# A change to a kernel

A Trainium2 kernel in raw Bass for eight cores. Each change is traced through the code before it is run; then its result is given, and at the end why.

## The inputs

From the reference program:

~~~python
D_MODEL = 1024
BATCH = 8
SEQ = 2048
DEPTH = 4
DEC_BATCH = 32
DEC_SEQ = 64
PAST_LEN = 1024
CHUNK = 64
HEAD_DIM = 64
N_HEADS = 8
KV_HEADS = 2
GROUP = N_HEADS // KV_HEADS
WINDOW = 128
WIN_CHUNKS = WINDOW // CHUNK
ATTN_WIDTH = N_HEADS * HEAD_DIM
KV_WIDTH = KV_HEADS * HEAD_DIM
CONV_DIM = 256
CONV_W = 3
MEM_HEADS = 4
MEM_WIDTH = MEM_HEADS * HEAD_DIM
N_MEM = 256
MIX_WIDTH = ATTN_WIDTH + CONV_DIM + MEM_WIDTH
SPLIT_IDX = [ATTN_WIDTH, ATTN_WIDTH + KV_WIDTH, ATTN_WIDTH + 2 * KV_WIDTH,
             ATTN_WIDTH + 2 * KV_WIDTH + CONV_DIM, ATTN_WIDTH + 2 * KV_WIDTH + 2 * CONV_DIM,
             ATTN_WIDTH + 2 * KV_WIDTH + 3 * CONV_DIM]
IN_WIDTH = ATTN_WIDTH + 2 * KV_WIDTH + 3 * CONV_DIM + MEM_WIDTH
D_FF = ((8 * D_MODEL // 3 + 255) // 256) * 256
EPS = 1e-6
ATTN_SCALE = HEAD_DIM ** -0.5
NEG = -1e30
kernel_name = "hymba_swa_sink_shortconv_memxattn_stream"
def setup_inputs(seed: int = 0) -> dict:
    key = jax.random.key(seed)
    ks = jax.random.split(key, 24)
    f32 = jnp.float32
    nrm = lambda k, shape, scale: jax.random.normal(k, shape, f32) * scale
    gain = lambda k, shape: 1.0 + 0.05 * jax.random.normal(k, shape, f32)
    win_rows = min(WINDOW, PAST_LEN)
    return {
        "x_prompt": nrm(ks[0], (BATCH, SEQ, D_MODEL), 1.0),
        "x_sample": nrm(ks[1], (DEC_BATCH, DEC_SEQ, D_MODEL), 1.0),
        "mem_prompt": nrm(ks[2], (BATCH, N_MEM, D_MODEL), 1.0),
        "cache_win_k": nrm(ks[3], (DEPTH, DEC_BATCH, win_rows, KV_HEADS, HEAD_DIM), 1.0),
        "cache_win_v": nrm(ks[4], (DEPTH, DEC_BATCH, win_rows, KV_HEADS, HEAD_DIM), 1.0),
        "cache_conv": nrm(ks[5], (DEPTH, DEC_BATCH, CONV_W - 1, CONV_DIM), 1.0),
        "cache_mem_k": nrm(ks[6], (DEPTH, DEC_BATCH, N_MEM, MEM_HEADS, HEAD_DIM), 1.0),
        "cache_mem_v": nrm(ks[7], (DEPTH, DEC_BATCH, N_MEM, MEM_HEADS, HEAD_DIM), 1.0),
        "attn_norm_g": gain(ks[8], (DEPTH, D_MODEL)),
        "w_in": nrm(ks[9], (DEPTH, D_MODEL, IN_WIDTH), D_MODEL ** -0.5),
        "q_norm_g": gain(ks[10], (DEPTH, HEAD_DIM)),
        "k_norm_g": gain(ks[11], (DEPTH, HEAD_DIM)),
        "sinks": nrm(ks[12], (DEPTH, N_HEADS), 0.5),
        "conv_w": nrm(ks[13], (DEPTH, CONV_W, CONV_DIM), CONV_W ** -0.5),
        "mem_norm_g": gain(ks[14], (DEPTH, D_MODEL)),
        "w_mem_kv": nrm(ks[15], (DEPTH, D_MODEL, 2 * MEM_WIDTH), D_MODEL ** -0.5),
        "mq_norm_g": gain(ks[16], (DEPTH, HEAD_DIM)),
        "mk_norm_g": gain(ks[17], (DEPTH, HEAD_DIM)),
        "out_norm_g": gain(ks[18], (DEPTH, MIX_WIDTH)),
        "w_out": nrm(ks[19], (DEPTH, MIX_WIDTH, D_MODEL), MIX_WIDTH ** -0.5),
        "ffn_norm_g": gain(ks[20], (DEPTH, D_MODEL)),
        "w_gate_up": nrm(ks[21], (DEPTH, D_MODEL, 2 * D_FF), D_MODEL ** -0.5),
        "w_down": nrm(ks[22], (DEPTH, D_FF, D_MODEL), D_FF ** -0.5),
    }
~~~

## The kernel

This version passes the check below. Parts that the changes do not touch are left out, as marked.

~~~python
import numpy as np
from contextlib import ExitStack
import concourse.bass as bass
import concourse.mybir as mybir
from concourse.bass_utils import run_bass_kernel_spmd
F32 = mybir.dt.float32
BF16 = mybir.dt.bfloat16
AF = mybir.ActivationFunctionType
ALU = mybir.AluOpType
DEPTH = 4
D = 1024
NCORES = 8
NG = 4
T = 576
TP = 512
# ... lines 16 to 21 left out
ORDER = [(2 * h + i, l) for h in range(2) for l in range(DEPTH) for i in range(2)]
NS = len(ORDER)
LAST = NS - 1
XBUF = [[0, 1, 2, 3], [4, 5, 6, 7], [8, 9, 0, 1], [2, 3, 4, 5]]
ITEMS = ["w0", "m0", "w1", "w2", "w3", "ws", "m1", "ms"]
NI = len(ITEMS)
BEFORE = [next((t for t in range(s) if ORDER[t] == (ORDER[s][0] - 1, ORDER[s][1])), -1) for s in range(NS)]
# ... lines 29 to 43 left out
    def mark(self, *key):
        self.n += self.by
        self.value[key] = self.n
        return self.sem, self.by
    def at(self, *key):
        return self.sem, self.value.get(key, 0)
# ... lines 50 to 52 left out
    def wait_ge(self, sem, value):
        if self.e is not None and self.seen.get(sem.name, 0) < value:
            self.seen[sem.name] = value
            self.e.wait_ge(sem, value)
class Nothing:
    def then_inc(self, sem, by):
        return self
    def wait_ge(self, sem, value):
        return self
    def matmul(self, *a, **k):
        return self
    def activation(self, **k):
        return self
    def tensor_tensor(self, **k):
        return self
# ... lines 68 to 73 left out
    def memset(self, *a):
        return self
# ... lines 76 to 79 left out
def build_program():
    nc = bass.Bass("TRN2", target_bir_lowering=False)
    L = DEPTH
# ... lines 83 to 86 left out
    xT_in = din("xT", [NG, 4, 128, 2 * T])
# ... lines 88 to 96 left out
    yT = dout("yT", [NG, 4, 128, 2 * T])
# ... lines 98 to 118 left out
    with ExitStack() as es:
        def sb(name, shape, dt):
            return es.enter_context(nc.sbuf_tensor(name, shape, dt))
        def signal(name, by=1):
            return Signal(es.enter_context(nc.semaphore(name)), by)
        xp = [sb("x%d" % i, [128, 2, T], F32) for i in range(10)]
        xa = sb("xa", [128, 8, T], BF16)
        mx = sb("mx", [128, 8, T], BF16)
        uq = sb("uq", [128, 8, T], BF16)
        kf = sb("kf", [128, T], F32)
        kh = sb("kh", [128, T], BF16)
# ... lines 130 to 133 left out
        a_f = sb("a_f", [128, 4, T], F32)
        pb = sb("pb", [128, 2, T + 2], F32)
        yb = sb("yb", [128, 2, T], F32)
        psm = sb("psm", [128, 2, 4], F32)
        sq = [sb("sq%d" % i, [128, 2, T], F32) for i in range(2)]
        sqs = [sb("sqs%d" % i, [128, T], BF16) for i in range(2)]
        sqh = sb("sqh0", [128, T], BF16)
        rs = [sb("rs%d" % i, [128, T], F32) for i in range(4)]
        pT = [sb("pT%d" % i, [128, 2, 512], BF16) for i in range(4)]
        pTs = [sb("pTs%d" % i, [128, 512], BF16) for i in range(2)]
        den = [sb("den%d" % i, [128, 512], F32) for i in range(2)]
# ... lines 145 to 152 left out
        esink = sb("esink", [128, L * 4], F32)
# ... lines 154 to 158 left out
        wb = [sb("w%d" % i, [128, 2048], BF16) for i in range(NW)]
        mrstd = sb("mrstd", [128, 256], F32)
        act = sb("act", [128, NJ, T], BF16)
        xs = [xa[:].rearrange("p a t -> p (a t)").bitcast(F32)[:, 2 * T * i:2 * T * i + 2 * T].rearrange("p (a t) -> p a t", a=2)
              for i in range(2)]
        ps = [es.enter_context(nc.psum_tensor("ps%d" % i, [128, 1024], F32)) for i in range(4)]
        mm_in, mm_hn, mm_sc, mm_pv = signal("mm_in"), signal("mm_hn"), signal("mm_sc"), signal("mm_pv")
        mm_ns, mm_out, mm_up, mm_dn, mm_mem = signal("mm_ns"), signal("mm_out"), signal("mm_up"), signal("mm_dn"), signal("mm_mem")
        a_uq, a_sqh, a_ln, a_rs, a_v = signal("a_uq"), signal("a_sqh"), signal("a_ln"), signal("a_rs"), signal("a_v")
        a_sq, a_exp, a_dln, a_den, a_silu = signal("a_sq"), signal("a_exp"), signal("a_dln"), signal("a_den"), signal("a_silu")
        a_mem, a_sink, a_cb, a_lift = signal("a_mem"), signal("a_sink"), signal("a_cb"), signal("a_lift")
# ... lines 170 to 176 stand in the diff
        ld_mvc = [signal("ld_mvc%d" % i, 16) for i in range(4)]
        ld_m = [signal("ld_m%d" % i, 16) for i in range(4)]
        st_g, st_p = [signal("st_g%d" % i, 16) for i in range(4)], [signal("st_p%d" % i, 16) for i in range(2)]
        st_y, st_m, st_d = [signal("st_y%d" % i, 16) for i in range(4)], [signal("st_m%d" % i, 16) for i in range(4)], signal("st_d", 16)
# ... lines 181 to 187 stand in the diff
        def gcol(l, j, n=1):
            return gtab[:, l * GL + j: l * GL + j + n]
        def xc(g, c):
            return xp[XBUF[g][c // 2]][:, c % 2, :]
        def xpair(g, i):
            return xp[XBUF[g][i]]
        def mc(c):
            return xp[8 + c // 4][:, c // 2 % 2, 256 * (c % 2):256 * (c % 2) + 256]
        def mpair(i):
            return xp[8 + i // 2][:, i % 2, 0:512]
        def u2(u, n=H):
            return halves(ps[u][:], n)
        def vones(i, h):
            return vall[:, i, h:h + 2, :].rearrange("p b n -> p (b n)")
        def memn(l):
            if l == 0:
                return [act[:, c, 0:256] for c in range(8)]
            w = wb[place["memn", l] % NW]
            return [w[:, 256 * c:256 * c + 256] for c in range(8)]
        mst = [den[i // 2][:, 256 * (i % 2):256 * (i % 2) + 256] for i in range(4)]
        mrs = [pT[i][:].rearrange("p a b -> p (a b)").bitcast(F32)[:, 0:256] for i in range(2)]
        def x_ready(s, i):
            g, l = ORDER[s]
            return ld_x[XBUF[g][i]].at(g) if l == 0 else v_x.at("dn", s - 2, 2 * i + 1, 1)
        def place_of(k, h=None):
            item, lo = ITEMS[k], slice(0, 128) if h is None else slice(64 * h, 64 * h + 64)
            if item == "ms":
# ... lines 215 to 223 stand in the diff
                return v.rearrange("p (c t) -> p c t", c=2)
            return v if item[0] == "m" else v.rearrange("p (a t) -> p a t", a=4)
        def emptied(n):
            kind, a, *b = tiles[n]
            if kind == "in":
                return mm_in.at(a, {0: "q1", 1: "q3", 2: "v", 6: "m1", 4: "cc1", 5: "cx1", 3: "cb1"}[b[0]])
            if kind == "out":
                return mm_out.at(a, 2 * b[0] + 1, 1) if a == LAST else mm_out.at(a, 2 * b[0] + 1)
            if kind == "up":
                return mm_up.at(a, b[0], 1)
            if kind == "dn":
                return mm_dn.at(a, b[0], 1, b[1])
            return mm_mem.at(a, "k1" if b == [7] else "v1")
        def tensor_program(e):
            w = Waits(e)
            free = {}
            def tile(*key, k=8):
                n = place[key]
                width = WD.shape[-1] if key[0] == "dn" else 2048
                w.wait_ge(*ld_w[n % NW].at(n))
                return wb[n % NW][:, 0:width].rearrange("p (k n) -> p k n", k=k)
            def bank(u):
                for b in (u, (u, 0), (u, 1)):
                    if b in free:
                        for sem, value in free[b] if isinstance(free[b], list) else [free[b]]:
                            w.wait_ge(sem, value)
            def half_product(u, b, wv, co, src, si, chunk=None):
                for kc in range(8):
                    if chunk is not None:
                        w.wait_ge(*chunk(kc))
                    m = e.matmul(ps[u][:, 512 * b:512 * b + H], wv[:, kc, co:co + 128], src[:, kc, H * si:H * si + H], start=kc == 0,
# ... lines 255 to 259 left out
            def sums(u, ones, src, sem, by, first=True, last=True):
                for si in range(2):
                    m = e.matmul(ps[u][:, 512 * si:512 * si + H], ones[:], src[:, H * si:H * si + H], start=first, stop=last)
                m.then_inc(sem, by)
            def inputs(s):
                g, l = ORDER[s]
                cols = {"q0": (0, 0), "q1": (0, 128), "q2": (1, 0), "q3": (1, 128), "k": (2, 0), "v": (2, 128), "m0": (6, 0),
                        "m1": (6, 128), "cc0": (4, 0), "cc1": (4, 128), "cx0": (5, 0), "cx1": (5, 128), "cb0": (3, 0), "cb1": (3, 128)}
                for name in INPUTS:
# ... lines 269 to 285 left out
                    if name == "v":
                        for tt in range(5):
                            t0 = 128 * tt if tt < 4 else 448
                            o = ps[u][:, 128 * tt:128 * tt + 128]
# ... lines 290 to 298 left out
            def memory(l, ua, ub):
# ... lines 300 to 302 left out
                for c in range(2):
                    for kc in range(8):
                        w.wait_ge(*v_mem.at(l, "n", kc))
                        m = e.matmul(ps[ua][:, 512 * c:512 * c + 256], wv[:, kc, 128 * c:128 * c + 128], mn[kc], start=kc == 0, stop=kc == 7)
# ... lines 307 to 310 left out
                for kt in range(2):
                    for kc in range(8):
                        m = e.matmul(ps[ub][:, 512 * kt:512 * kt + 256], mn[kc][:, 128 * kt:128 * kt + 128], wv[:, kc, :], start=kc == 0,
# ... lines 314 to 317 left out
                for c in range(2):
                    w.wait_ge(*a_mem.at(l, "q%d" % c))
                    e.matmul(ps[ua][:, 512 * c:512 * c + 256], bd64[:], sqs[c][:, 0:256], start=True, stop=True).then_inc(
                        *mm_mem.mark(l, "s%d" % c))
                free[ua] = a_mem.at(l, "l1")
            def scores(s, k):
                g, l = ORDER[s]
                item = ITEMS[k]
# ... lines 326 to 331 left out
                w.wait_ge(*v_car.at(BEFORE[s]))
                if item[0] == "w" and item != "ws":
                    p = int(item[1])
                    qc = 128 * p
                    for kd in range(0 if 4 * g + p > 0 else 1, 2):
                        for h in range(2):
                            lo = slice(64 * h, 64 * h + 64)
                            if kd:
                                keys = kh[lo, qc:qc + 128]
                            elif p:
                                keys = kh[lo, qc - 128:qc]
                            else:
                                keys = kcar[l][lo, :]
                            m = e.matmul(ps[us[h]][:, 512 * kd:512 * kd + 512], keys, uq[lo, 0:4, qc:qc + 128], start=True, stop=True,
                                         tile_position=(64 * h, 0))
                elif item == "ws":
                    w.wait_ge(*ld_c["kcT"].at(s))
                    for kd in range(2):
                        for h in range(2):
                            lo = slice(64 * h, 64 * h + 64)
                            keys = kh[lo, 448:576] if kd else kcT[lo, :]
                            m = e.matmul(ps[us[h]][:, 256 * kd:256 * kd + 256], keys, uq[lo, 0:4, TP:T], start=True, stop=True,
                                         tile_position=(64 * h, 0))
                elif item == "ms":
                    w.wait_ge(*v_uq.at(s, "m1"))
                    w.wait_ge(*ld_c["mkcT"].at(s))
                    for c in range(2):
                        for kt in range(2):
                            for h in range(2):
                                lo = slice(64 * h, 64 * h + 64)
                                m = e.matmul(ps[us[h]][:, 128 * c + 64 * kt:128 * c + 64 * kt + 64], mkcT[lo, c, 128 * kt:128 * kt + 128],
                                             uq[lo, 4 + c, TP:T], start=True, stop=True, tile_position=(64 * h, 0))
                else:
                    c = int(item[1])
                    w.wait_ge(*v_uq.at(s, "m%d" % c))
                    w.wait_ge(*v_mem.at(l, "k%d" % c))
                    for kt in range(2):
                        for h in range(2):
                            lo = slice(64 * h, 64 * h + 64)
                            m = e.matmul(ps[us[h]][:, 512 * kt:512 * kt + 512], mkh[l][lo, c, 128 * kt:128 * kt + 128], uq[lo, 4 + c, 0:TP],
                                         start=True, stop=True, tile_position=(64 * h, 0))
                m.then_inc(*mm_sc.mark(s, k))
                free[us[0]] = a_exp.at(s, k, 0)
                free[us[1]] = a_exp.at(s, k, 1)
            def values(s, k):
                g, l = ORDER[s]
                item = ITEMS[k]
                u = 3
# ... lines 380 to 386 stand in the diff
                        for kd in range(2):
                            m = e.matmul(ps[u][:, 512 * h:512 * h + 256], vones(4 if kd else 9, h), pTs[h][:, 256 * kd:256 * kd + 256],
                                         start=kd == 0, stop=kd == 1)
                        m.then_inc(*mm_pv.mark(s, k, h))
                elif item == "ms":
                    for i in range(4):
                        w.wait_ge(*ld_mvc[i].at(s))
                    for h in range(2):
                        for c in range(2):
                            for kt in range(2):
                                m = e.matmul(ps[u][:, 512 * h + 64 * c:512 * h + 64 * c + 64], vones(26 + 2 * kt + c, h),
                                             pp[h][:, 0, 128 * c + 64 * kt:128 * c + 64 * kt + 64], start=kt == 0, stop=kt == 1)
                        m.then_inc(*mm_pv.mark(s, k, h))
                elif item[0] == "m":
                    c = int(item[1])
                    w.wait_ge(*v_mem.at(l, "v1"))
                    for h in range(2):
                        for kt in range(2):
                            m = e.matmul(ps[u][:, 512 * h:512 * h + 512], vones(10 + 4 * l + 2 * kt + c, h), pp[h][:, kt, :], start=kt == 0,
                                         stop=kt == 1)
                        m.then_inc(*mm_pv.mark(s, k, h))
# ... lines 408 to 419 stand in the diff
                for c in range(8):
                    for si in range(2):
                        for k in range(NJ):
                            if k % 11 == 0:
                                wv = tile("dn", s, c, k // 11, k=11)
                            if k == 0:
                                bank((0, si))
                            if c == 0 and si == 0:
                                w.wait_ge(*v_act.at(s, k))
                            m = e.matmul(ps[0][:, 512 * si:512 * si + H], wv[:, k % 11, :], act[:, k, H * si:H * si + H], start=k == 0,
                                         stop=k == NJ - 1)
# ... lines 431 to 435 left out
            def attention(s):
# ... lines 437 to 447 left out
                for k in range(NI):
                    if k + 1 < NI:
                        scores(s, k + 1)
                    values(s, k)
                    fill(FILL[2 + k])
                    if k == NI - 2:
# ... lines 454 to 457 left out
                        sums(1, ones512, sqs[0], *mm_ns.mark(s, "a1"), first=False)
# ... lines 459 to 488 left out
            def last_sums(si):
                w.wait_ge(*v_sqs.at(LAST, "h", si))
                bank((3, 1))
                e.matmul(ps[3][:, 512:512 + H], ones1024[:], sqs[0][:, H * si:H * si + H], start=True, stop=True).then_inc(
# ... lines 493 to 508 left out
            def xsums(s):
# ... lines 510 to 513 left out
                sums(1, ones1024, sqs[1], *mm_ns.mark(s, "x1"), first=False)
# ... lines 515 to 523 left out
            def tokens():
                for i in range(4):
                    w.wait_ge(*a_mem.at("t", i))
                    for j in range(2):
                        m = e.matmul(ps[1][:, 0:256], ones1024[:], sqs[i % 2][:, 256 * j:256 * j + 256], start=i + j == 0, stop=i + j == 4)
# ... lines 529 to 545 left out
        def scalar_program(e):
# ... lines 547 to 564 left out
            def head(s, name, before=None):
# ... lines 566 to 568 left out
                if name[0] != "c":
                    if before is not None:
                        w.wait_ge(*mm_hn.at(s, before))
# ... lines 572 to 576 left out
            def inputs(s):
                sums = [name[1:] for name in INPUTS if name[0] == "."]
                for n, name in enumerate(INPUTS):
# ... lines 580 to 583 left out
                    elif name[0] == ".":
                        head_norm(s, name[1:])
                    elif name == "k":
# ... lines 587 to 589 left out
                    elif name == "v":
                        u = bank_of["v"]
                        w.wait_ge(*mm_in.at(s, "v"))
                        if s:
                            w.wait_ge(*v_car.at(s - 1))
                        e.activation(out=vtok[:, 0:4], in_=ps[u][:, 0:512].rearrange("p (t h n) -> p t h n", t=4, h=2), func=AF.Copy)
                        e.activation(out=vtok[64:128, 4], in_=ps[u][64:128, 512:640].rearrange("p (t n) -> p t n", t=2),
                                     func=AF.Copy).then_inc(*a_v.mark(s))
                    elif name in ("cb0", "cb1"):
                        w.wait_ge(*mm_in.at(s, name))
                        e.activation(out=halves(a_f[:, int(name[2]), :]), in_=u2(bank_of[name]), func=AF.Copy).then_inc(*a_cb.mark(s, name))
                    elif name not in ("cx0", "cx1"):
# ... lines 602 to 604 left out
                    if n == H3 and s:
                        w.wait_ge(*v_add.at(s - 1, "h2"))
                        square(sq[0][:], xpair(ORDER[s - 1][0], 3)[:], s - 1, "h3")
                    if name == "cx1" and s == 0:
                        memory(0, 1, 2)
            def memory(l, ua, ub):
                for c in range(2):
                    w.wait_ge(*mm_mem.at(l, "k%d" % c))
                    if l:
                        w.wait_ge(*v_at.at(2 * l - 1, NI - 1))
                    e.activation(out=mst[c], in_=ps[ua][:, 512 * c:512 * c + 256], func=AF.Copy).then_inc(*a_mem.mark(l, "k%d" % c))
# ... lines 616 to 619 left out
                for kt in range(2):
                    w.wait_ge(*mm_mem.at(l, "v%d" % kt))
                    e.activation(out=mst[2 + kt], in_=ps[ub][:, 512 * kt:512 * kt + 256], func=AF.Copy).then_inc(*a_mem.mark(l, "v%d" % kt))
                for c in range(2):
                    w.wait_ge(*mm_mem.at(l, "s%d" % c))
                    e.activation(out=mrs[c], in_=ps[ua][:, 512 * c:512 * c + 256], func=AF.Ln, bias=EPS).then_inc(*a_mem.mark(l, "l%d" % c))
# ... lines 626 to 628 left out
            def exps(s, k):
                g, l = ORDER[s]
                item = ITEMS[k]
                w.wait_ge(*mm_sc.at(s, k))
                for h in range(2):
                    u, p = 1 + h, pT[2 * (k % 2) + h]
                    if item == "ws":
                        e.activation(out=pTs[h][:, 0:256], in_=ps[u][:, 0:256], func=AF.Exp, scale=0.125)
                        m = e.activation(out=pTs[h][64:128, 256:512], in_=ps[u][64:128, 256:512], func=AF.Exp, scale=0.125)
                    else:
                        if k > 1:
                            w.wait_ge(*mm_pv.at(s, k - 2, h))
                        if item == "ms":
                            m = e.activation(out=p[:, 0, 0:256], in_=ps[u][:, 0:256], func=AF.Exp, scale=0.125)
                        else:
                            k0 = 1 if k == 0 and g == 0 else 0
                            m = e.activation(out=p[:, k0:2, :], in_=u2(u, 512)[:, k0:2, :], func=AF.Exp, scale=0.125)
                    m.then_inc(*a_exp.mark(s, k, h))
            def weigh(s, k):
                item = ITEMS[k]
                n = {"ms": 128, "ws": 256}.get(item, 512)
                d = den[k % 2]
                if item[0] == "m":
                    if k > 1:
                        w.wait_ge(*v_at.at(s, k - 2))
                    for h in range(2):
                        w.wait_ge(*mm_pv.at(s, k, h))
                        m = e.activation(out=d[64 * h:64 * h + 64, 0:n], in_=ps[3][64 - 64 * h:128 - 64 * h, 512 * h:512 * h + n],
# ... lines 657 to 663 stand in the diff
                    m = e.activation(out=d[:, 0:n], in_=d[:, 0:n], func=AF.Ln)
                m.then_inc(*a_dln.mark(s, k))
                w.wait_ge(*a_dln.at(s, k))
                e.activation(out=d[:, 0:n], in_=d[:, 0:n], func=AF.Exp, scale=-1.0).then_inc(*a_den.mark(s, k))
            def xsquare(s, i):
                w.wait_ge(*x_ready(s, i))
                w.wait_ge(*mm_in.at(s - 1, "cb1"))
                if i > 1:
                    w.wait_ge(*v_add.at(s, "x%d" % (i - 1)))
                square(xs[1 if i == 0 else 0], xpair(ORDER[s][0], i)[:], s, "x%d" % i)
            def hsquare(s, i):
# ... lines 675 to 677 left out
                elif i == 1:
# ... lines 679 to 681 left out
                square(sq[1 if i == 0 else 0][:], xpair(ORDER[s][0], i)[:], s, "h%d" % i)
            def attention(s):
                more = s < LAST
# ... lines 685 to 690 left out
                for k in range(NI):
                    if k + 1 < NI:
                        exps(s, k + 1)
                    if k == NI - 1:
# ... lines 695 to 698 left out
                    if k == NI - 2:
                        w.wait_ge(*v_at.at(s, ITEMS.index("ws")))
                        w.wait_ge(*v_sqs.at(s, "conv"))
                        square(sq[1][:], a_f[:, 0:2, :], s, "a0")
                        w.wait_ge(*v_add.at(s - 1, "h3"))
                        square(sq[0][:], a_f[:, 2:4, :], s, "a1")
                    if SQ_FIRST:
                        weigh(s, k)
                    if k in XSQUARE and more:
                        xsquare(s + 1, XSQUARE.index(k))
                w.wait_ge(*v_at.at(s, NI - 1))
                w.wait_ge(*v_sqs.at(s, "a0"))
                square(sq[1][:], pb[:, :, 0:T], s, "mem")
                if more:
# ... lines 713 to 729 left out
            def last_norm():
# ... lines 731 to 735 left out
                for si in range(2):
                    t = slice(H * si, H * si + H)
                    for i in range(4):
                        w.wait_ge(*v_x.at("out", s, 2 * i + 1, si))
                        e.activation(out=squares4[i][:, :, t], in_=xpair(ORDER[s][0], i)[:, :, t], func=AF.Square).then_inc(
                            *a_sq.mark(s, "h%d" % i, si))
                    w.wait_ge(*mm_ns.at(s, "h", si))
                    e.activation(out=r[:, t], in_=ps[3][:, 512:512 + H], func=AF.Ln, bias=EPS).then_inc(*a_ln.mark(s, "h", si))
                    w.wait_ge(*a_ln.at(s, "h", si))
                    e.activation(out=r[:, t], in_=r[:, t], func=AF.Exp, scale=-0.5).then_inc(*a_rs.mark(s, "h", si))
            w.wait_ge(*ld_g.at())
            for l in range(L):
                m = e.activation(out=esink[:, 4 * l:4 * l + 4], in_=gcol(l, 42, 4), func=AF.Exp)
# ... lines 749 to 753 left out
            for i in range(4):
                w.wait_ge(*ld_m[i].at())
# ... lines 756 to 759 left out
            e.activation(out=mrstd[:], in_=ps[1][:, 0:256], func=AF.Ln, bias=EPS).then_inc(*a_mem.mark("tl"))
# ... lines 761 to 771 left out
        def vector_program(e):
# ... lines 773 to 778 left out
            def fold(src, o, *key):
                e.tensor_tensor(out=sqs[o][:], in0=src[:, 0, :], in1=src[:, 1, :], op=ALU.add).then_inc(*v_sqs.mark(*key))
            def gather(two, *key):
                e.tensor_tensor(out=two[1][:], in0=two[1][:], in1=two[0][:], op=ALU.add).then_inc(*v_add.mark(*key))
            def head_scale(s, name):
                l = ORDER[s][1]
# ... lines 785 to 787 left out
            def inputs(s):
                g, l = ORDER[s]
                for n, name in enumerate(INPUTS):
# ... lines 791 to 794 left out
                    elif name in ("cx0", "cx1"):
# ... lines 796 to 798 left out
                    elif name == "k":
# ... lines 800 to 804 left out
                    elif name == ".k":
                        keys(s)
                        hscale(s - 1, 6, 7)
                    elif name == "v":
                        u = bank_of["v"]
                        w.wait_ge(*a_v.at(s))
                        if g == NG - 1:
                            w.wait_ge(*st_g[3].at(s - 2))
                            e.tensor_copy(out=stg[0][:], in_=ps[u][:, 384:512]).then_inc(*v_stg.mark(s, "vp"))
                        w.wait_ge(*st_g[1].at(s - 1))
                        e.tensor_copy(out=stg[1][64:128, :], in_=ps[u][64:128, 512:640]).then_inc(*v_stg.mark(s, "v"))
                        hscale(s - 1, 2, 6)
                    elif name == "cb0":
# ... lines 818 to 828 left out
            def convolution(s, part):
                if part == 0:
                    borders(s)
                elif part < 3:
                    taps(s, part - 1)
                elif part == 3:
                    tails(s)
                else:
                    c = part - 4
                    w.wait_ge(*a_cb.at(s, "cb%d" % c))
                    w.wait_ge(*v_cnv.at(s, c, 5))
                    e.tensor_tensor(out=yb[:, c, :], in0=a_f[:, c, :], in1=yb[:, c, :], op=ALU.mult).then_inc(*v_cb.mark(s, "cb%d" % c))
            def hscale(s, c0, c1):
                if s < 0:
                    return
                g, l = ORDER[s]
# ... lines 845 to 848 left out
            def products(s, c):
                w.wait_ge(*mm_in.at(s, "cx%d" % c))
                w.wait_ge(*a_uq.at(s, "cc%d" % c))
                e.tensor_tensor(out=halves(pb[:, c, 2:2 + T]), in0=u2(bank_of["cx%d" % c]), in1=halves(uq[:, 6 + c, :]),
                                op=ALU.mult).then_inc(*v_pb.mark(s, "cx%d" % c))
            def borders(s):
                g, l = ORDER[s]
                if g == 0:
                    e.memset(pb[:, :, 0:2], 0.0)
                else:
                    w.wait_ge(*v_ptl.at(BEFORE[s], "car"))
                    e.tensor_copy(out=pb[:, :, 0:2], in_=pcar[l][:])
                w.wait_ge(*ld_cv.at())
                e.tensor_copy(out=psm[:, :, 0:2], in_=cv[:, 16 * l:16 * l + 16].rearrange("p (c s r) -> p c s r", c=2, s=4)[:, :, g, :])
                w.wait_ge(*v_pb.at(s, "cx1"))
                e.tensor_copy(out=psm[:, :, 2:4], in_=pb[:, :, 2 + TP:4 + TP]).then_inc(*v_cnv.mark(s, "psm"))
            def taps(s, c):
                l = ORDER[s][1]
                col = [gcol(l, 36 + 2 * r + c) for r in range(3)]
                w.wait_ge(*v_cnv.at(s, "psm"))
                e.tensor_scalar(out=yb[:, c, :], in0=pb[:, c, 0:T], scalar1=col[0], scalar2=None, op0=ALU.mult).then_inc(*v_cnv.mark(s, c, 0))
                for r in (1, 2):
                    w.wait_ge(*v_cnv.at(s, c, r - 1))
                    e.scalar_tensor_tensor(out=yb[:, c, :], in0=pb[:, c, r:r + T], scalar=col[r], in1=yb[:, c, :], op0=ALU.mult,
                                           op1=ALU.add).then_inc(*v_cnv.mark(s, c, r))
            def tails(s):
                g, l = ORDER[s]
                for r in range(3):
                    for c in range(2):
                        col = gcol(l, 36 + 2 * r + c)
                        w.wait_ge(*v_cnv.at(s, c, 2 + r))
                        y = yb[:, c, TP:TP + 2]
                        if r == 0:
                            m = e.tensor_scalar(out=y, in0=psm[:, c, 0:2], scalar1=col, scalar2=None, op0=ALU.mult)
                        else:
                            m = e.scalar_tensor_tensor(out=y, in0=psm[:, c, r:r + 2], scalar=col, in1=y, op0=ALU.mult, op1=ALU.add)
                        m.then_inc(*v_cnv.mark(s, c, 3 + r))
                w.wait_ge(*st_p[0].at(s - 1))
                e.tensor_copy(out=ptl[0][:], in_=pb[:, :, T:T + 2]).then_inc(*v_ptl.mark(s, 0))
                if g == NG - 1:
                    w.wait_ge(*st_p[1].at(s - 2))
                    e.tensor_copy(out=ptl[1][:], in_=pb[:, :, TP:TP + 2]).then_inc(*v_ptl.mark(s, 1))
                else:
                    e.tensor_copy(out=pcar[l][:], in_=pb[:, :, TP:TP + 2]).then_inc(*v_ptl.mark(s, "car"))
            def keys(s):
                g, l = ORDER[s]
# ... lines 895 to 897 left out
                if g == NG - 1:
                    scale(kf[:, 384:TP], kf[:, 384:TP], gcol(l, 33), r[:, 384:TP], *v_stg.mark(s, "kp"))
                scale(kf[:, TP:T], kf[:, TP:T], gcol(l, 33), r[:, TP:T], *v_stg.mark(s, "k"))
            def memory_tokens(l):
# ... lines 902 to 904 left out
                    w.wait_ge(*a_mem.at("tr"))
                for c, mn in enumerate(memn(l)):
                    scale(mn, mc(c), gcol(l, 16 + c), mrstd[:], *v_mem.mark(l, "n", c))
            def memory(l):
                for c in range(2):
                    w.wait_ge(*a_mem.at(l, "r%d" % c))
                    scale(mst[c], mst[c], gcol(l, 35), mrs[c], *v_mem.mark(l, "f%d" % c))
                for c in range(2):
                    w.wait_ge(*v_mem.at(l, "f%d" % c))
                    e.tensor_copy(out=mkh[l][:, c, :], in_=mst[c]).then_inc(*v_mem.mark(l, "k%d" % c))
                for kt in range(2):
# ... lines 916 to 929 stand in the diff
                if k < 2 and s in (0, *(t + 1 for t in MEMSTEP)):
                    for i in range(4):
# ... lines 932 to 941 stand in the diff
                    w.wait_ge(*mm_pv.at(s, k, h))
                    m = e.tensor_copy(out=place_of(k, h), in_=raw_values(k, h))
                m.then_inc(*v_lift.mark(s, k))
            def divide(s, k):
                item = ITEMS[k]
                n = {"ms": 128, "ws": 256}.get(item, 512)
# ... lines 948 to 955 stand in the diff
                e.tensor_tensor(out=o, in0=o, in1=d, op=ALU.mult).then_inc(*v_at.mark(s, k))
            def out_scale(s, name, c0, c1):
                l = ORDER[s][1]
                r = rsb(s, name)
                src, m0 = {"a": (a_f, 0), "conv": (yb, 4), "mem": (pb, 6)}[name]
                for c in range(c0, c1):
                    scale(mx[:, m0 + c, :], src[:, c, 0:T], gcol(l, 24 + m0 + c), r[:], *v_mx.mark(s, name, c))
            def xadd(s, i):
                c, si = i // 2, i % 2
                o = xc(ORDER[s][0], c)[:, H * si:H * si + H]
                w.wait_ge(*mm_dn.at(s, c, si, 1))
                w.wait_ge(*(v_x.at("out", s, c, 1) if s == LAST else v_x.at("out", s, c)))
                e.tensor_tensor(out=o, in0=ps[0][:, 512 * si:512 * si + H], in1=o, op=ALU.add).then_inc(*v_x.mark("dn", s, c, si))
            def attention(s):
                g, l = ORDER[s]
                due = [0]
                def xadds(upto):
                    while s and due[0] < min(upto, 16):
                        xadd(s - 1, due[0])
                        due[0] += 1
                more = s < LAST
# ... lines 977 to 983 stand in the diff
                        denominators(s, k)
# ... lines 985 to 992 stand in the diff
                    if k == CONV:
                        w.wait_ge(*mm_up.at(s - 1, NJ - 1, 1))
                        out_scale(s, "conv", 0, 2)
                    if k == NI - 2:
                        w.wait_ge(*a_sq.at(s, "a0"))
                        w.wait_ge(*mm_ns.at(s, "x1"))
                        fold(sq[1], 1, s, "a0")
                        w.wait_ge(*a_sq.at(s, "a1"))
                        w.wait_ge(*mm_ns.at(s, "conv"))
                        fold(sq[0], 0, s, "a1")
                    if k == NI - 2 and more:
# ... lines 1004 to 1011 left out
                if g < NG - 1:
                    e.tensor_copy(out=kcar[l][:], in_=kh[:, 384:512])
                    e.tensor_copy(out=vcar[l], in_=vtok[:, 3]).then_inc(*v_car.mark(s))
                if more:
# ... lines 1016 to 1020 left out
                if more:
# ... lines 1022 to 1036 left out
            def xscale(s, c0, c1):
                g, l = ORDER[s]
# ... lines 1039 to 1043 left out
            def hadd(s, c):
                g, l = ORDER[s]
# ... lines 1046 to 1048 left out
                e.tensor_tensor(out=o, in0=u2(TURN[c % 4]), in1=o, op=ALU.add).then_inc(*v_x.mark("out", s, c))
            def outputs(s):
                more = s < LAST
                if more:
# ... lines 1053 to 1056 left out
                for c in range(3, 7):
                    if more:
# ... lines 1059 to 1066 left out
            def last_outputs():
                s = LAST
                g, l = ORDER[s]
                for si in range(2):
# ... lines 1071 to 1079 left out
                    t = slice(H * si, H * si + H)
                    e.tensor_tensor(out=sqs[0][:, t], in0=sq[1][:, 0, t], in1=sq[1][:, 1, t], op=ALU.add).then_inc(*v_sqs.mark(s, "h", si))
                last_scale(1, 0, 8)
            def last_hadd(c, si):
                b = (8 * si + c) % 7
                o = xc(ORDER[LAST][0], c)[:, H * si:H * si + H]
                w.wait_ge(*mm_out.at(LAST, c, si))
                w.wait_ge(*x_ready(LAST, c // 2))
                e.tensor_tensor(out=o, in0=ps[b // 2][:, 512 * (b % 2):512 * (b % 2) + H], in1=o, op=ALU.add).then_inc(
                    *v_x.mark("out", LAST, c, si))
            def last_gather(i, si):
                t = slice(H * si, H * si + H)
# ... lines 1092 to 1095 left out
                e.tensor_tensor(out=sq[1][:, :, t], in0=sq[1][:, :, t], in1=squares4[i][:, :, t], op=ALU.add).then_inc(
                    *v_add.mark(LAST, "h%d" % i, si))
            def last_scale(si, c0, c1):
                g, l = ORDER[LAST]
                t = slice(H * si, H * si + H)
# ... lines 1101 to 1125 left out
            w.wait_ge(*ld_g.at())
# ... lines 1127 to 1146 left out
        def gpsimd_program(e):
            w = Waits(e)
            for n, key in enumerate(tiles):
# ... lines 1150 to 1153 left out
                src = WD[ORDER[key[1]][1], key[3], key[2]] if key[0] == "dn" else WA[
                    key[1] if key[0] == "mem" else ORDER[key[1]][1], key[2] + {"in": 0, "mem": 0, "out": 9, "up": 13}[key[0]]]
                if n >= NW:
                    w.wait_ge(*emptied(n - NW))
                if n == 0:
                    w.wait_ge(*ld_x[XBUF[0][2]].at(0))
                e.dma_start(out=wb[n % NW][:, 0:src.shape[-1]], in_=src).then_inc(*ld_w[n % NW].mark(n))
        def caches(e, w, s):
            g, l = ORDER[s]
            w.wait_ge(*mm_pv.at(s - 1, NI - 1, 1))
            e.dma_start(out=kcT[:], in_=kcT_in[l, g]).then_inc(*ld_c["kcT"].mark(s))
            e.dma_start(out=vc, in_=vc_in[l, g].rearrange("p (h n) -> p h n", h=2)).then_inc(*ld_c["vc"].mark(s))
            e.dma_start(out=mkcT[:], in_=mkcT_in[l, g].rearrange("(c p) k -> p c k", p=128)).then_inc(*ld_c["mkcT"].mark(s))
            for i in range(4):
                kt, c = i // 2, i % 2
                e.dma_start(out=mvc[:, i], in_=mvc_in[l, g, 128 * kt:128 * kt + 128, 128 * c:128 * c + 128].rearrange(
                    "p (h n) -> p h n", h=2)).then_inc(*ld_mvc[i].mark(s))
        def sync_program(e):
            w = Waits(e)
            def load_x(g, i):
                b = XBUF[g][i]
                e.dma_start(out=xp[b][:], in_=xT_in[g, i]).then_inc(*ld_x[b].mark(g))
            def heads_out(s):
                g, l = ORDER[s]
                w.wait_ge(*v_stg.at(s, "k"))
                e.dma_start(out=o_ks[l, g, :, 64:128], in_=kf[:, TP:T]).then_inc(*st_g[0].mark(s))
                if g == NG - 1:
                    w.wait_ge(*v_stg.at(s, "kp"))
                    e.dma_start(out=o_kp[l], in_=kf[:, 384:TP]).then_inc(*st_g[2].mark(s))
                w.wait_ge(*v_ptl.at(s, 0))
                e.dma_start(out=o_cs[l, :, :, g, :], in_=ptl[0][:]).then_inc(*st_p[0].mark(s))
                if g == NG - 1:
                    w.wait_ge(*v_ptl.at(s, 1))
# ... lines 1187 to 1191 left out
            def memory_out(l):
                for c in range(2):
                    w.wait_ge(*v_mem.at(l, "f%d" % c))
# ... lines 1195 to 1198 left out
            def store_y(s):
                g = ORDER[s][0]
                if g == 0:
                    w.wait_ge(*v_mem.at(DEPTH - 1, "n", 7))
# ... lines 1203 to 1208 left out
                for i in range(4):
                    if s == LAST and i == 3:
                        for c, t0, t1, si in ((0, 0, T, 1), (1, 0, H, 0), (1, H, T, 1)):
                            w.wait_ge(*v_x.at("dn", s, 6 + c, si))
                            e.dma_start(out=yT[g, 3, :, T * c + t0:T * c + t1], in_=xpair(g, 3)[:, c, t0:t1]).then_inc(*st_y[3].mark(g, c, si))
# ... lines 1214 to 1220 left out
            e.dma_start(out=gtab[:], in_=gtab_in).then_inc(*ld_g.mark())
            for i in range(4):
                load_x(0, i)
            for i in range(4):
                e.dma_start(out=mpair(i), in_=memT_in[i]).then_inc(*ld_m[i].mark())
            e.dma_start(out=cv[:], in_=cv_in).then_inc(*ld_cv.mark())
            w.wait_ge(*ld_w[8 % NW].at(8))
# ... lines 1228 to 1235 left out
            for s in range(NS):
                if s and ORDER[s - 1][1] == L - 1:
# ... lines 1238 to 1243 left out
            for st in stores:
# ... lines 1245 to 1250 left out
        with nc.Block() as block:
            @block.tensor
            def _(e):
                tensor_program(e)
            @block.scalar
            def _(e):
                scalar_program(e)
            @block.vector
            def _(e):
                vector_program(e)
            @block.gpsimd
            def _(e):
                gpsimd_program(e)
            @block.sync
# ... lines 1265 to 1270 left out
def _prep_shared(inp):
    L = DEPTH
# ... lines 1273 to 1297 left out
    def cols(v):
        return np.asarray(v, np.float32).reshape(8, 128).T
# ... lines 1300 to 1318 left out
def _prep_core(inp, core):
    L = DEPTH
    xp = np.asarray(inp["x_prompt"][core], np.float32)
    xs = np.asarray(inp["x_sample"][4 * core:4 * core + 4], np.float32)
    xT = np.empty((NG, D, T), np.float32)
    for g in range(NG):
        xT[g, :, 0:TP] = xp[TP * g:TP * (g + 1)].T
        xT[g, :, TP:T] = xs[g].T
    sl = slice(4 * core, 4 * core + 4)
# ... lines 1328 to 1333 left out
    return {
        "xT": np.ascontiguousarray(xT.reshape(NG, 4, 2, 128, T).transpose(0, 1, 3, 2, 4)).reshape(NG, 4, 128, 2 * T),
        "memT": np.ascontiguousarray(np.asarray(inp["mem_prompt"][core], np.float32).T.reshape(4, 2, 128, 256).transpose(0, 2, 1, 3)).reshape(4, 128, 512),
# ... lines 1337 to 1343 left out
def kernel(**inputs):
    L = DEPTH
# ... lines 1346 to 1351 left out
    for core in range(NCORES):
# ... lines 1353 to 1367 left out
    for core in range(NCORES):
# ... lines 1369 to 1383 left out
~~~

## The check

Each version is built for the chip and then run in the instruction-level simulator with its race detector on. The run must end, and the outputs must be finite and agree with the reference within bounds. A version can fail by a data race, a semaphore race, a deadlock, NaN or inf, wrong values, a read of memory that it has not written, or a refusal by the build. The simulator fills memory that was never written with NaN and refuses most reads of bytes that still belong to an earlier tile.

## Change 1, to the kernel above

~~~diff
--- before.py
+++ after.py
@@ -170,7 +170,7 @@
         v_set, v_uq, v_kf, v_kh, v_stg = signal("v_set"), signal("v_uq"), signal("v_kf"), signal("v_kh"), signal("v_stg")
         v_add, v_sqs, v_xa, v_mx, v_x = signal("v_add"), signal("v_sqs"), signal("v_xa"), signal("v_mx"), signal("v_x")
         v_act, v_pb, v_cb, v_den, v_at = signal("v_act"), signal("v_pb"), signal("v_cb"), signal("v_den"), signal("v_at")
-        v_msk, v_car, v_ptl, v_cnv, v_mem, v_lift = [signal(n) for n in ("v_msk", "v_car", "v_ptl", "v_cnv", "v_mem", "v_lift")]
+        v_car, v_ptl, v_cnv, v_mem, v_lift = [signal(n) for n in ("v_car", "v_ptl", "v_cnv", "v_mem", "v_lift")]
         ld_w = [signal("ld_w%d" % i, 16) for i in range(NW)]
         ld_x = [signal("ld_x%d" % i, 16) for i in range(10)]
         ld_g, ld_cv, ld_c = signal("ld_g", 16), signal("ld_cv", 16), {k: signal("ld_" + k, 16) for k in ("kcT", "vc", "mkcT")}
@@ -181,7 +181,7 @@
         stores = st_g + st_p + st_y + st_m + [st_d]
         signals = [mm_in, mm_hn, mm_sc, mm_pv, mm_ns, mm_out, mm_up, mm_dn, mm_mem, a_uq, a_sqh, a_ln, a_rs, a_v, a_sq, a_exp, a_dln,
                    a_den, a_silu, a_mem, a_sink, a_cb, a_lift, v_lift, v_set, v_uq, v_kf, v_kh, v_stg, v_add, v_sqs, v_xa, v_mx, v_x, v_act, v_pb, v_cb,
-                   v_den, v_at, v_msk, v_car, v_ptl, v_cnv, v_mem, ld_g, ld_cv] + ld_w + ld_x + list(ld_c.values()) + ld_mvc + ld_m + stores
+                   v_den, v_at, v_car, v_ptl, v_cnv, v_mem, ld_g, ld_cv] + ld_w + ld_x + list(ld_c.values()) + ld_mvc + ld_m + stores
         squares4 = [sq[1], sq[0], xs[0], xs[1]]
         rs_slot = {}
         bank_of = {name: TURN[i % 4] for i, name in enumerate(INPUTS)}
@@ -215,9 +215,17 @@
                 return pb[lo, :, TP:T]
             if item[0] == "m":
                 return pb[lo, int(item[1]), 0:TP]
-            return a_f[lo, :, TP:T] if item == "ws" else a_f[lo, :, 128 * int(item[1]):128 * int(item[1]) + 128]
+            if item == "ws":
+                return a_f[lo, :, TP:T]
+            return a_f[lo, :, 128 * int(item[1]):128 * int(item[1]) + 128].rearrange("p a (c t) -> p c a t", c=2)
+        def chunks(ap):
+            return ap.rearrange("p (c a t) -> p c a t", c=2, a=4)
+        def window_bank(lo, h):
+            return ps[3][lo, :].rearrange("p (c h a t) -> p c h a t", c=2, h=2, a=4)[:, :, h]
         def raw_values(k, h):
             item = ITEMS[k]
+            if item[0] == "w" and item != "ws":
+                return window_bank(slice(64 * h, 64 * h + 64), h)
             n = {"ms": 128, "ws": 256}.get(item, 512)
             v = ps[3][64 * h:64 * h + 64, 512 * h:512 * h + n]
             if item == "ms":
@@ -380,7 +388,7 @@
                 bank(u)
                 pp = pT[2 * (k % 2):2 * (k % 2) + 2]
                 for h in range(2):
-                    w.wait_ge(*(v_msk.at(s, k, h) if item in ("w0", "w1", "w2", "w3") else a_exp.at(s, k, h)))
+                    w.wait_ge(*a_exp.at(s, k, h))
                 if item == "ws":
                     w.wait_ge(*ld_c["vc"].at(s))
                     for h in range(2):
@@ -408,12 +416,20 @@
                 else:
                     p = int(item[1])
                     w.wait_ge(*a_v.at(s))
-                    k0 = 0 if 4 * g + p > 0 else 1
+                    before = p - 1 if p else 5 + l
+                    first = 4 * g + p == 0
+                    def block(kd, c, h, lo=slice(0, 128), **more):
+                        queries = pp[h][lo, kd, :].rearrange("p (a t) -> p a t", a=4)[:, :, 64 * c:64 * c + 64]
+                        return e.matmul(ps[u][:, 512 * c + 256 * h:512 * c + 256 * h + 256], vones(p if kd else before, h)[lo], queries, **more)
+                    low, high = slice(0, 64), slice(64, 128)
                     for h in range(2):
-                        for kd in range(k0, 2):
-                            vi = p if kd else p - 1 if p else 5 + l
-                            m = e.matmul(ps[u][:, 512 * h:512 * h + 512], vones(vi, h), pp[h][:, kd, :], start=kd == k0, stop=kd == 1)
-                        m.then_inc(*mm_pv.mark(s, k, h))
+                        block(1, 0, h, low, start=True, stop=first, tile_position=(0, 0))
+                        if not first:
+                            block(0, 1, h, high, start=True, stop=False, tile_position=(64, 0))
+                    for h in range(2):
+                        if not first:
+                            block(0, 0, h, start=False, stop=True)
+                        block(1, 1, h, start=first, stop=True).then_inc(*mm_pv.mark(s, k, h))
                 free[u] = [a_dln.at(s, k), v_lift.at(s, k)] if item[0] == "m" else [v_den.at(s, k), a_lift.at(s, k)]
             def down(s):
                 free[0, 0] = free[0, 1] = free[0]
@@ -657,7 +673,7 @@
                                          func=AF.Ln)
                 else:
                     for h in range(2):
-                        w.wait_ge(*mm_pv.at(s, k, h))
+                        w.wait_ge(*mm_pv.at(s, k, h if item == "ws" else 1))
                         m = e.activation(out=place_of(k, h), in_=raw_values(k, h), func=AF.Copy)
                     m.then_inc(*a_lift.mark(s, k))
                     w.wait_ge(*v_den.at(s, k))
@@ -916,14 +932,6 @@
                     w.wait_ge(*a_mem.at(l, "v%d" % kt))
                     e.tensor_copy(out=mvb[l][:, 2 * kt:2 * kt + 2], in_=mst[2 + kt].rearrange("p (c h n) -> p c h n", c=2, h=2)).then_inc(
                         *v_mem.mark(l, "v%d" % kt))
-            def masks(s, k):
-                g, l = ORDER[s]
-                for h in range(2):
-                    p = pT[2 * (k % 2) + h]
-                    w.wait_ge(*a_exp.at(s, k, h))
-                    if k or g:
-                        e.memset(p[0:64, 0, :].rearrange("p (a t) -> p a t", a=4)[:, :, 64:128].bitcast(F32), 0.0)
-                    e.memset(p[64:128, 1, :].rearrange("p (a t) -> p a t", a=4)[:, :, 0:64].bitcast(F32), 0.0).then_inc(*v_msk.mark(s, k, h))
             def denominators(s, k):
                 l = ORDER[s][1]
                 n = 256 if ITEMS[k] == "ws" else 512
@@ -932,10 +940,15 @@
                         w.wait_ge(*st_m[i].at(MEMSTEP[s - 1] if s else 0))
                 w.wait_ge(*a_sink.at())
                 for h in range(2):
-                    w.wait_ge(*mm_pv.at(s, k, h))
-                    m = e.tensor_tensor(out=den[k % 2][64 * h:64 * h + 64, 0:n].rearrange("p (a q) -> p a q", a=4),
-                                        in0=ps[3][64 - 64 * h:128 - 64 * h, 512 * h:512 * h + n].rearrange("p (a q) -> p a q", a=4),
-                                        in1=esink[64 * h:64 * h + 64, 4 * l:4 * l + 4].unsqueeze(2).to_broadcast([64, 4, n // 4]), op=ALU.add)
+                    w.wait_ge(*mm_pv.at(s, k, h if ITEMS[k] == "ws" else 1))
+                    o, sink = den[k % 2][64 * h:64 * h + 64, 0:n], esink[64 * h:64 * h + 64, 4 * l:4 * l + 4]
+                    if ITEMS[k] == "ws":
+                        m = e.tensor_tensor(out=o.rearrange("p (a q) -> p a q", a=4),
+                                            in0=ps[3][64 - 64 * h:128 - 64 * h, 512 * h:512 * h + n].rearrange("p (a q) -> p a q", a=4),
+                                            in1=sink.unsqueeze(2).to_broadcast([64, 4, n // 4]), op=ALU.add)
+                    else:
+                        m = e.tensor_tensor(out=chunks(o), in0=window_bank(slice(64 - 64 * h, 128 - 64 * h), h),
+                                            in1=sink.unsqueeze(1).unsqueeze(3).to_broadcast([64, 2, 4, 64]), op=ALU.add)
                 m.then_inc(*v_den.mark(s, k))
             def lift(s, k):
                 for h in range(2):
@@ -948,8 +961,10 @@
                 o, d = place_of(k), den[k % 2][:, 0:n]
                 if item == "ms":
                     d = d.rearrange("p (c t) -> p c t", c=2)
+                elif item == "ws":
+                    d = d.rearrange("p (a t) -> p a t", a=4)
                 elif item[0] == "w":
-                    d = d.rearrange("p (a t) -> p a t", a=4)
+                    d = chunks(d)
                 if item[0] == "m":
                     w.wait_ge(*v_lift.at(s, k))
                 w.wait_ge(*a_den.at(s, k))
@@ -977,7 +992,6 @@
                 w.wait_ge(*a_sq.at(s, "conv"))
                 w.wait_ge(*mm_ns.at(s - 1, "h"))
                 fold(sq[1], 0, s, "conv")
-                masks(s, 0)
                 for k in range(NI):
                     done = sum(FILL[:2 + k])
                     if ITEMS[k][0] == "w":
@@ -985,8 +999,6 @@
                     else:
                         lift(s, k)
                     xadds((done + 14) // 22)
-                    if k + 1 < NI and ITEMS[k + 1] in ("w1", "w2", "w3"):
-                        masks(s, k + 1)
                     xadds((done + 20) // 22)
                     divide(s, k)
                     xadds((done + 28) // 22)
~~~

### Trace

1. The diff, hunk by hunk.
- Signal lists: `v_msk` leaves the declaration and `signals`.
- `place_of`: w0–w3 get a 4-D view (c, a, t) of `a_f`. `window_bank` and `raw_values` take the matching view of ps[3], and `chunks` that of `den`.
- `values`: the wait becomes `a_exp` for every item.
- `values`, window branch: eight blocks of 256 columns. Bank c of ps[3] now holds query chunk c, with head h at 256*h.
- `weigh`: the copy waits for `mm_pv.at(s, k, 1)`.
- `masks` is removed with both of its calls.
- `denominators` and `divide`: new views, and the `mm_pv` wait of h=1.

2. Names and removed waits. Is `v_msk` still used? Its printed users were `values` and `masks`, and both changed. `masks` also carried the Vector waits on `a_exp`. Vector's next consumer, `denominators`, waits for `mm_pv`, which TensorE marks only after waiting for both `a_exp` values. The order that is needed survives.

3. Is the masking still right without the memsets? The old zeros covered kd=0, keys 0–63, queries 64–127, and kd=1, keys 64–127, queries 0–63. The new blocks contract chunk 0 over kd=1 low and all of kd=0, and chunk 1 over kd=0 high and all of kd=1. These are the same pairs. For g=0, p=0 (`first`), kd=0 of `pT` is not written by `exps`, and both kd=0 calls sit behind `if not first`. No NaN enters there.

4. Shapes. `queries` is [64 or 128, 4, 64], 256 columns, into a 256-column output. `sink` goes [64,4] to [64,1,4,1] to [64,2,4,64]; `chunks(o)` is [64,2,4,64] and `window_bank` is [64,2,4,64]. Each has at most three free dimensions. `place_of(k)` in `divide` is [128,2,4,64] and matches `chunks(d)`, since `den` is written in (c,a,t) order. These agree.

5. Row tiles. Low runs at (0,0) into bank 0, and high at (64,0) into bank 1. The Trainium skill's PSUM page forbids different row tiles in one bank at once. The issue order is low→bank 0, high→bank 1, low→bank 0, high→bank 1, so each bank sees one of these two row tiles, and the later full blocks use all 128 rows. The arrangement keeps the half-row tiles apart.

6. Reuse of `pT`. `exps(s, k+2)` waits for `mm_pv.at(s, k, h)`, except for `ws`, which writes `pTs` and not `pT`. For h=0 that mark sits on `block(1, 1, 0)`, after the other three h=0 reads in TensorE order. The skill's TensorE page says matmuls complete in program order, so the buffer is free then.

7. Accumulation bits, on a middle trip with `first` False (g=1, p=1). The question is whether the early partial sums are still marked when the second loop adds. The calls, in order:
- h=0: `block(1, 0, h, low, start=True, stop=first, ...)` writes bank 0, columns 0–255, on all 128 partitions.
- h=0: `block(0, 1, h, high, start=True, stop=False, ...)` writes bank 1, columns 0–255.
- h=1: `block(1, 0, h, low, start=True, ...)` writes bank 0, columns 256–511.
- h=1: `block(0, 1, h, high, start=True, ...)` writes bank 1, columns 256–511.
- Second loop, h=0: `block(0, 0, h, start=False, stop=True)` targets bank 0, columns 0–255, then `block(1, 1, h, start=first, stop=True)` targets bank 1, columns 0–255.

The skill's PSUM page states that a start clears the bits of the whole 2 KiB bank on the quadrants written, and not only of the addressed columns. `vones` gives 128 output columns, so all four quadrants are covered. The third call therefore clears the bits of columns 0–255 of bank 0, whose group is still open, and the fourth does so in bank 1.

The h=0 call in the second loop finds clear bits and overwrites. Head row 0's chunk 0 loses its kd=1 low keys, in both the value rows and the ones rows; chunk 1 loses its kd=0 high keys. For h=1 no start follows its own in either bank, since the second loop uses start=False when `first` is False, so h=1 adds correctly.

8. First and last trips. With g=0, p=0, each bank-0 block is a complete group and `block(1, 1, h, start=True)` is alone in its output. Clearing bits harms no data there, so w0 of group 0 is right. For p=3, and for w0–w3 of every later group, step 7 applies. Each affected query loses 64 of 192 keys for half of the heads, in every layer. The denominator loses the same keys, so on a chip the result stays finite but is a softmax over the wrong set. A 64-key loss is far beyond rounding.

9. PSUM readers. Before, at head h, Scalar read partitions 64h of bank h while Vector read partitions 64-64h of bank h. Across different h the banks differed. Now each read spans both banks. Scalar's h=1 copy covers partitions 64–127 of banks 0 and 1, and so does Vector's h=0 `tensor_tensor`. Both engines start from `mm_pv.at(s, k, 1)`, and `denominators` has no wait on `a_lift`.

If Scalar finishes its h=0 copy before Vector finishes its h=0 add, the two meet in one bank and quadrant. The skill lists read against read on one bank × quadrant as a collision. Nothing orders the two, but it depends on timing, and on whether the detector counts two reads of disjoint columns. This is a real second fault, of less certain standing.

10. Release of ps[3]. `free[u]` lists `v_den` and `a_lift`, each marked after its engine's h=1 read, so the next `values` cannot overwrite early. No wait cycle appears: Scalar's `v_den` wait needs only `mm_pv` and the older `den` conditions.

11. Weighing. The lost partial sums of step 7 occur on a chip on every schedule, from w1 of the first group onward, and there give finite wrong outputs. The reader overlap of step 9 is possible and would surface as a bank conflict if it is caught. The certain fault ranks first, so the forecast is finite values outside the bounds.

Verdict before the run: it gives wrong values (chance of passing: 6 in 100).

### Result

The version failed with a data race.

~~~text
PsumBankConflict: PSUM bank conflict (core 0): Activation READ(ps3) and the earlier DVE READ(ps3) both use PSUM bank 6, partitions 64-95, and nothing orders them: the earlier instruction is DVE instruction #69 and engine Activation is only synchronized with DVE instructions through #68.
Prior Instruction I-33230 : DVE TensorTensor out=[dt.float32@den0_set:[[512, 64], [1, 512]]] in=[dt.float32@ps3_set+65536:[[1024, 64], [512, 2], [1, 256]], dt.float32@esink_set:[[16, 64], [0, 2], [1, 4], [0, 64]]] op=AluOpType.add 
Current Instruction I-28726 : ACT Activation out=[dt.float32@a_f_set+147456:[[2304, 64], [64, 2], [576, 4], [1, 64]]] in=[dt.float32@ps3_set+65792:[[1024, 64], [512, 2], [1, 256]], 0, 1, 0] func=ActivationFunctionType.Copy  update:S[a_lift]++1
~~~

## Trying a fix

Step 9 found it: DVE #69 is the h=0 add of `denominators`, and the Activation READ is the h=1 copy of `weigh`, both in bank 6, partitions 64-95. The copy must wait for `v_den`. Step 7's cleared partial sums also need each head finished before the next head's start.

~~~diff
--- before.py
+++ after.py
@@ -427,6 +427,4 @@
                         if not first:
                             block(0, 1, h, high, start=True, stop=False, tile_position=(64, 0))
-                    for h in range(2):
-                        if not first:
                             block(0, 0, h, start=False, stop=True)
                         block(1, 1, h, start=first, stop=True).then_inc(*mm_pv.mark(s, k, h))
@@ -675,4 +673,6 @@
                     for h in range(2):
                         w.wait_ge(*mm_pv.at(s, k, h if item == "ws" else 1))
+                        if item != "ws":
+                            w.wait_ge(*v_den.at(s, k))
                         m = e.activation(out=place_of(k, h), in_=raw_values(k, h), func=AF.Copy)
                     m.then_inc(*a_lift.mark(s, k))
~~~

Scalar's window copies now follow both Vector reads of ps[3]. Scalar already waited for `v_den` directly afterwards, and `denominators` needs no `a_lift`, so no wait cycle is added. Each head's groups close before the next start clears the bank. The half-row blocks still alternate banks, with full-row blocks between heads. The remaining risk is a conflict or row-tile objection that the first message hid. Chance of passing: 84 in 100.

The patched version passed the check.

The run confirms that the two hunks together pass; neither was tested alone, and the patched version was not run on a chip. The wait cures the collision, mirror pair included. It gives up any overlap of Scalar's window copies with Vector's adds. All four half-row blocks no longer lead. "Step 7's cleared partial sums also need each head finished" is too strong: the PSUM page's one start per bank would serve too.

## Why change 1 failed

The rule that decides the case is in the message and on the Trainium skill's PSUM page: two engines may not access one bank and quadrant together, reads included. Before the change, head h used its own bank, with Scalar on partitions 64h and Vector on 64-64h, so the two engines were in different quadrants.

A chip would be exposed too: the page measured `PSUM_COLLISION` and wrong data for overlapping ScalarE and VectorE reads, disjoint columns included. Whether these two overlap there depends on timing, not run.

The trace in hindsight. Step 9 found the pair and the missing wait; step 11 ranked it wrongly: "The certain fault ranks first, so the forecast is finite values outside the bounds." The overlap was treated as a matter of timing and the check as possibly blind to reads of disjoint columns. The page cited in step 9 already covers read against read and disjoint columns, and the check runs a race detector, which reports a pair that nothing orders.

Step 8 also gave the order: `w0` of group 0 has correct values, so the wrong sums begin no earlier than `w1`. The unordered reads already exist in `w0`.

Step 7's second fault stands by the skill page's whole-bank clear, though no run reached it. The patched version does not have it: each head's blocks are complete before the next head's `start=True` clears the bank's bits, and a clear leaves the data.

To carry over. When a PSUM result is relaid, recompute bank and partitions for every access, and require that any two on different engines that share a bank and quadrant are ordered, even reads of disjoint columns. Rank such a pair by the first item it occurs in.
